# A change to a kernel

A Trainium2 kernel in raw Bass. Each change is traced through the code before it is run; then its result is given, and at the end why.

## The inputs

From the reference program:

~~~python
D_MODEL = 1024
BATCH = 1
SEQ = 1024
DEPTH = 1
D_MIX = D_MODEL
C_CONV = D_MIX // 2
V_HEAD = 64
N_HEADS = (D_MIX - C_CONV) // V_HEAD
QK_NOPE = 64
QK_ROPE = 32
QK_HEAD = QK_NOPE + QK_ROPE
Q_LORA = D_MODEL // 4
KV_LORA = D_MODEL // 8
CONV_K = 31
CONV_PAD = CONV_K // 2
D_FF = 256 * ((8 * D_MODEL // 3 + 255) // 256)
N_MOD = 9
W_IN_COLS = 2 * C_CONV + Q_LORA + KV_LORA + QK_ROPE
ROPE_THETA = 10000.0
Q_BLOCK = 128
EPS = 1e-6
kernel_name = "hybrid_conv_mla_macaron_adaln_encoder"
_drawn_inputs = setup_inputs
def setup_inputs(seed: int = 0) -> dict:
    key = jax.random.key(seed)
    ks = jax.random.split(key, 24)
    def w(k, shape, fan_in):
        return jax.random.normal(k, shape, jnp.float32) * (fan_in ** -0.5)
    def gain(k, shape):
        return 1.0 + 0.01 * jax.random.normal(k, shape, jnp.float32)
    def bias(k, shape):
        return 0.01 * jax.random.normal(k, shape, jnp.float32)
    L = DEPTH
    return {
        "x": jax.random.normal(ks[0], (BATCH, SEQ, D_MODEL), jnp.float32),
        "c": jax.random.normal(ks[1], (BATCH, D_MODEL), jnp.float32),
        "positions": jnp.broadcast_to(jnp.arange(SEQ, dtype=jnp.int32), (BATCH, SEQ)),
        "w_ada": w(ks[2], (L, D_MODEL, N_MOD * D_MODEL), D_MODEL),
        "b_ada": bias(ks[3], (L, N_MOD * D_MODEL)),
        "ffn1_wg": w(ks[4], (L, D_MODEL, D_FF), D_MODEL),
        "ffn1_wu": w(ks[5], (L, D_MODEL, D_FF), D_MODEL),
        "ffn1_wd": w(ks[6], (L, D_FF, D_MODEL), D_FF),
        "w_in": w(ks[7], (L, D_MODEL, W_IN_COLS), D_MODEL),
        "g_q_lat": gain(ks[8], (L, Q_LORA)),
        "g_kv_lat": gain(ks[9], (L, KV_LORA)),
        "w_q_up": w(ks[10], (L, Q_LORA, N_HEADS * QK_HEAD), Q_LORA),
        "w_kv_up": w(ks[11], (L, KV_LORA, N_HEADS * (QK_NOPE + V_HEAD)), KV_LORA),
        "g_q_head": gain(ks[12], (L, QK_HEAD)),
        "g_k_head": gain(ks[13], (L, QK_HEAD)),
        "conv_w": w(ks[14], (L, CONV_K, 1, C_CONV), CONV_K),
        "conv_b": bias(ks[15], (L, C_CONV)),
        "g_conv_ln": gain(ks[16], (L, C_CONV)),
        "b_conv_ln": bias(ks[17], (L, C_CONV)),
        "w_out": w(ks[18], (L, D_MIX, D_MODEL), D_MIX),
        "ffn2_wg": w(ks[19], (L, D_MODEL, D_FF), D_MODEL),
        "ffn2_wu": w(ks[20], (L, D_MODEL, D_FF), D_MODEL),
        "ffn2_wd": w(ks[21], (L, D_FF, D_MODEL), D_FF),
        "g_final": gain(ks[22], (L, D_MODEL)),
    }
def setup_inputs(seed=0):
    import zlib
    import numpy as np
    out = dict(_drawn_inputs(seed))
    spreads = {}
    factors = {'b_ada': 4.855,
     'g_q_lat': 8.0,
     'g_kv_lat': 8.0,
     'g_q_head': 8.0,
     'g_k_head': 8.0,
     'conv_b': 8.0,
     'g_conv_ln': 8.0,
     'b_conv_ln': 8.0,
     'g_final': 5.628}
    for name, (base, spread) in spreads.items():
        noise = np.random.default_rng([zlib.crc32(name.encode()), seed]).standard_normal(out[name].shape)
        drawn = base * np.exp(spread * noise) if base else spread * noise
        out[name] = __import__('jax').numpy.asarray(drawn.astype(out[name].dtype))
    for name, factor in factors.items():
        out[name] = (out[name] * factor).astype(out[name].dtype)
    return out
~~~

## The kernel

This version passes the check below. Parts that the changes do not touch are left out, as marked.

~~~python
from contextlib import ExitStack
import numpy as np
import concourse.bass as bass
from concourse import mybir
from concourse.alu_op_type import AluOpType as ALU
ACT = mybir.ActivationFunctionType
AX_X = mybir.AxisListType.X
F32 = mybir.dt.float32
F32R = mybir.dt.float32r
I32 = mybir.dt.int32
P = 128
HALF = 512
# ... lines 13 to 15 left out
def build(nc, A, out):
    D = A["x"].shape[2]
    S = A["x"].shape[1]
    FF = A["ffn1_wg"].shape[2]
    KC = D // P
# ... lines 21 to 35 left out
    N_MOD = A["w_ada"].shape[2] // D
    SH1, S1, G1, SHM, SMX, GM, SH2, S2, G2 = range(N_MOD)
# ... lines 38 to 50 left out
    with ExitStack() as ctx:
        def sem(name):
            return ctx.enter_context(nc.semaphore(name))
        def region(size, *variants):
            made = []
            for v in variants:
                with ExitStack() as inner:
                    used = 0
                    for name, shape, dt in v:
                        used += int(np.prod(shape[1:])) * 4
                        made.append(inner.enter_context(nc.sbuf_tensor(name, shape, dt)))
                    assert used <= size, (v, used, size)
            ctx.enter_context(nc.sbuf_tensor(f"region_{made[0].name}", [P, size // 4], F32))
            return made
        def sb(name, shape, dt=F32):
            return ctx.enter_context(nc.sbuf_tensor(name, shape, dt))
        KB = 1024
        ident = sb("ident", [P, P])
        ones = sb("ones", [P, P])
        CC = CH // P
        V_BADA, V_C = 0, N_MOD * KC
# ... lines 72 to 74 left out
        NV = V_GKV + KVL // P
        vect = sb("vect", [P, NV])
        silu_c = sb("silu_c", [P, KC])
        modc = sb("modc", [P, N_MOD * KC])
# ... lines 79 to 85 left out
        HC = KC // 2
        FORM = [P, 2, HC, HALF]
# ... lines 88 to 105 left out
        W1, ring, PX, PW, E0, E1, sq, rt = region(
            32 * KB, [("W1", [P, CPG, 2, 2, KC, P], F32R)],
            [("ring", [P, 8, 2, HC, P], F32R)],
# ... lines 109 to 113 left out
        PT, R3m, XS, _xs4, ada_first, _xs5, third_c, T2, T3, wl, czh, czl, qkT, _x4, mixT = region(
            32 * KB, [("PT", [P, 2, 2, 2, HALF], F32R), ("R3m", [P, NT, HALF], F32)], [("XS", [P, NT, D], F32)],
            [("_xs4", [P, THALF, D], F32), ("ada_first", [P, KC, 2, 2 * P], F32)],
            [("_xs5", [P, THALF, D], F32), ("third_c", [P, HC, 2, 3 * P], F32)],
# ... lines 118 to 123 left out
        def block_rows(st, c):
            if st < 2:
                return (ada_first, ada_wide)[st][:, c]
            of, first = (third_a, 0) if c < 2 else (third_b, 2) if c < HC else (third_c, HC)
            return of[:, c - first]
        BLOCK_KC = ((0, 1), (2, 3, 4), (5, 6, 7))
# ... lines 130 to 141 left out
        ada_raw, ada_acc, grow, _r8, third_b, B12, adat, lata, cwr, posr, posf, posc, zz, pp, gm_row = region(
            16 * KB, [("ada_raw", [P, 2, D], F32), ("ada_acc", [P, D], F32), ("grow", [P, D], F32)],
# ... lines 144 to 149 left out
            [("pp", [P, 2, S], F32), ("gm_row", [P, D], F32)])
        tmp = sb("tmp", [P, 2, HALF])
        ps = ctx.enter_context(nc.psum_tensor("ps", [P, 8, HALF], F32))
        MISC = 7
# ... lines 154 to 156 left out
        consts = sem("consts")
        vec_tr = sem("vec_tr")
        vec_ok = sem("vec_ok")
        silu_ok = sem("silu_ok")
        ada01_in = [[sem(f"ada_block{st}_in{half}") for half in range(2)] for st in range(3)]
        first_step, first_sum, first_col = sem("first_step"), sem("first_sum"), sem("first_col")
        acc_used = sem("acc_used")
# ... lines 164 to 170 stand in the diff
        h_dram = nc.dram_tensor("h_saved_rows", (P, NT, D), F32).ap()
        class Sems:
            pass
        sumsq, mean_sq, rms_inv, scaled = sem("sumsq"), sem("mean_sq"), sem("rms_inv"), sem("scaled")
        turned, modulated, x_hi, x_lo = sem("turned"), sem("modulated"), sem("x_hi"), sem("x_lo")
        class Norm:
            def __init__(self, before, banks, forms):
# ... lines 178 to 180 left out
                self.t_forms = before // 2 * 4 * HC
# ... lines 182 to 185 left out
            def place(self, u):
                h, i = divmod(u, KC)
                return h, i, i // 2 + HC * (i % 2) if self.forms and h == 1 else i
            def cut(self, h, kc):
                i = kc if h == 0 or not self.forms else 2 * (kc % HC) + kc // HC
# ... lines 191 to 235 left out
        ns[2].aside = grow[:]
# ... lines 237 to 276 left out
        def act_hi_gu(e, f, g, c, gate_free, ms=(0, 1)):
            for m in ms:
                raw = (rawg, rawu)[m]
                e.wait_ge(*(f.g_in, f.u_in)[m](g * 16 + 16))
                if m == 0 and gate_free is not None:
                    e.wait_ge(*f.gu_mm(gate_free))
                e.activation(W1[:, c, m, HI], raw[:, :, c * P:(c + 1) * P], ACT.Copy).then_inc(f.gu_hi.sem, 1)
# ... lines 284 to 293 left out
        def x_form(h, kc, xx):
            return ((B11, B21), (B12, B22))[h][kc // HC][:, xx, kc % HC]
        def pe_gateup(e, f, n, g, first=False, after={}, ahead=KC, x_at=x_old, bank_free=None):
            for s, (c, h) in enumerate(FIRST_STEPS if first else STEPS):
                if not (first and s < 2):
                    e.wait_ge(*f.mul(g * 4 + s - 1))
                for m in range(2):
                    e.wait_ge(*f.gu_lo(g * (2 * CPG) + (2 * c + m + 1)))
                    bank = 2 * (s % 2) + m
                    if bank_free is not None and s < 2:
# ... lines 304 to 347 left out
        def quadrant(M, c, j):
            return (rawg, rawu)[M % 2][:, j * HC:(j + 1) * HC, c * P:(c + 1) * P]
        def summed(n):
            return sums[:, n].rearrange("p (k j) -> p k j", j=P)
        def left_source(M, k):
            return {K_P1: (quadrant(M, 0, 0), 0), K_P2: (quadrant(M, 0, 1), 0), K_P3: (summed(2), 3), K_P6: (summed(1), 2),
                    K_P7: (summed(3), 4), K_P5: (summed(0), 1), K_P4: (quadrant(M, 1, 1), 0)}[k]
        def wait_raw(e, f, M):
            e.wait_ge(*(f.g_in, f.u_in)[M % 2](16 * (M // 2 + 1)))
        def dve_first_sum(e, f, n, s):
            a11, a12, a21, a22 = (quadrant(FIRST_M, c, j) for c in range(2) for j in range(2))
            a, b, op, need = ((a21, a22, ALU.add, 0), (summed(0), a11, ALU.subtract, 1), (a12, summed(1), ALU.subtract, 2),
                              (a11, a21, ALU.subtract, 0))[s]
            if s == 0:
                wait_raw(e, f, FIRST_M)
                e.wait_ge(t_lo, n.t_forms + 2 * HC)
            if need:
                e.wait_ge(*f.w_sum(need))
            e.tensor_tensor(summed(s), a, b, op).then_inc(f.w_sum.sem, 1)
        def pool_sums(e, f, n, M):
            a11, a12, a21, a22 = (quadrant(M, c, j) for c in range(2) for j in range(2))
            wait_raw(e, f, M)
            e.wait_ge(t_lo, n.t_forms + 2 * HC)
            done = (M - FIRST_M) * 4
            for s, (a, b, op, need, freed) in enumerate(((a21, a22, ALU.add, 0, K_P5), (summed(0), a11, ALU.subtract, 1, K_P6),
                                                         (a12, summed(1), ALU.subtract, 2, K_P3),
# ... lines 374 to 378 left out
                e.tensor_tensor(summed(s), a, b, op).then_inc(f.w_sum.sem, 1)
        def act_left_hi(e, f, M, k):
# ... lines 381 to 389 left out
            e.activation(ring[:, n % RING, HI], src, ACT.Copy).then_inc(f.w_hi.sem, 1)
# ... lines 391 to 398 left out
        def pe_product(e, f, n, M, k):
            place = product(M, k) - 1
            e.wait_ge(*f.w_lo(place + 1))
            if M == FIRST_M:
# ... lines 403 to 406 left out
                elif k >= K_P6:
                    e.wait_ge(t_lo, n.t_forms + (2 * HC + 2 * (k - K_P6 + 1) if f is fs[0] else 4 * HC))
# ... lines 409 to 417 left out
        def act_first(e, f, M):
# ... lines 419 to 423 left out
            e.activation(tmp[:, M % 2], ps[:, product_bank(M, K_P1)], ACT.Copy).then_inc(f.w_first.sem, 1)
# ... lines 425 to 430 left out
        def dve_out(e, f, M, what):
# ... lines 432 to 436 left out
            def slot(what):
# ... lines 438 to 442 left out
                elif f is fs[0]:
                    e.wait_ge(t_lo, 4 * HC)
# ... lines 445 to 471 left out
        def pool_hidden_sums(e, f, n, g, parts):
            if g == 0:
# ... lines 474 to 476 left out
                e.wait_ge(t_lo, n.t_forms + 4 * HC)
# ... lines 478 to 567 left out
        def act_cut(e, f, n):
# ... lines 569 to 574 left out
            e.activation(pair(f, n)[:, 0, HI], left_raw(n), ACT.Copy).then_inc(f.cut_hi.sem, 1)
            wait_right(e, f, n)
            e.activation(pair(f, n)[:, 1, HI], right_raw(n), ACT.Copy).then_inc(f.cut_hi.sem, 1)
# ... lines 578 to 598 left out
        def act_p1(e, f, t):
            e.wait_ge(*f.step_mm(GROUPS))
            e.activation(ub(t), bank_of(J_P1, t), ACT.Copy).then_inc(f.p_first.sem, 1)
# ... lines 602 to 606 left out
        def dve_result(e, f, what, t):
# ... lines 608 to 634 left out
            else:
                place = {"C11": ob, "C12": ob, "C22": wb, "C21": ub}[what[:3]](t)
                h = int(what[2]) - 1
                cols = slice(h * HALF, (h + 1) * HALF)
                if what[3] == "*":
                    e.wait_ge(*f.p_out(p_made(what[:3], t)))
                    ins = e.tensor_tensor(place, place, grow[:, cols], ALU.mult)
                else:
# ... lines 643 to 646 left out
                    ins = e.tensor_tensor(H[:, tile, cols], H[:, tile, cols], place, ALU.add)
                    if what in ("C12+", "C21+"):
                        ins.then_inc(f.added.sem, 1)
                    elif f is fs[1] and what == "C22+" and tile == LAST_TILE:
# ... lines 651 to 694 left out
        def down_bank_free(e, f, j, t):
# ... lines 696 to 698 left out
            elif j == J_P2:
                if t == 0:
                    e.wait_ge(*f.w_out(out_made(LAST_M, "C21")))
                if t == 3:
                    e.wait_ge(mod_ok, N_MOD - 1)
# ... lines 704 to 729 left out
        def act_square(e, n, t):
# ... lines 731 to 733 left out
            e.activation(n.aside if aside else n.rows(t), H[:, t], ACT.Square, accum_out=stat[:, t:t + 1])\
                .then_inc(sumsq, 1)
        def act_scale_row(e, n, t):
            e.wait_ge(rms_inv, n.tiles + t + 1)
            e.activation(n.rows(t), H[:, t], ACT.Copy, scale=stat[:, 2 * NT + t:2 * NT + t + 1]).then_inc(scaled, 1)
        def act_norm(e, n, shift, scale, ready, before_unit, before_rows, before_second=None):
# ... lines 740 to 754 left out
            if before_second is not None:
# ... lines 756 to 759 left out
        def t_source(n, p):
            x = (sums, SG if n.tiles == 0 else late)[p // 2]
            return base[:, p], x[:, 2 * (p % 2)], x[:, 2 * (p % 2) + 1], base[:, HC + p]
# ... lines 763 to 772 left out
        def act_hi_t(e, n, p):
            for i, (to, src) in enumerate(zip(T_ORDER, t_source(n, p))):
                e.wait_ge(t_add, n.t_forms + 4 * p + i + 1)
                e.activation(to[:, HI, p], src, ACT.Copy).then_inc(t_hi, 1)
# ... lines 777 to 781 left out
        def act_hi_late(e, n, i):
            for p in (2, 3):
                e.wait_ge(t_add, n.t_forms + 4 * p + i + 1)
                e.activation(T_ORDER[i][:, HI, p], t_source(n, p)[i], ACT.Copy).then_inc(t_hi, 1)
        def dve_lo_late(e, n, place):
            i = BY_FORM[place]
            for a, p in enumerate((2, 3)):
                e.wait_ge(t_hi, n.t_forms + 2 * HC + 2 * place + a + 1)
# ... lines 790 to 799 left out
        def pe_turn_unit(e, n, u):
# ... lines 801 to 806 left out
            for j in range(THALF):
                mm = e.transpose(ps[:, banks[i % len(banks)], j * P:(j + 1) * P],
                                 n.rows(h * THALF + j)[:, kc * P:(kc + 1) * P], ident[:])
            mm.then_inc(turned, 1)
# ... lines 811 to 815 left out
        def act_modulate(e, n, shift, scale, u):
            h, i, kc = n.place(u)
            e.wait_ge(turned, n.units + u + 1)
            if not n.forms and u >= 2:
                e.wait_ge(x_lo, n.units + u - 1)
            e.activation(modulated_at(n, u), ps[:, n.banks[h][i % len(n.banks[h])]], ACT.Identity,
                         bias=modc[:, shift * KC + kc:shift * KC + kc + 1],
                         scale=modc[:, scale * KC + kc:scale * KC + kc + 1]).then_inc(modulated, 1)
# ... lines 824 to 832 left out
        def sp_ada_piece(e, v, kc):
            if v == G1 and kc < 2:
                e.wait_ge(*fs[0].gu_mm(4))
            else:
                e.wait_ge(ada_step, v * KC + kc - 1)
            e.dma_start(ada_raw[:, kc % 2], ada_d[:, kc, v * D:(v + 1) * D]).then_inc(ada_in[kc % 2], 16)
        def dve_ada_piece(e, v, kc, src=None):
            if src is None:
                src = ada_raw[:, kc % 2]
                e.wait_ge(ada_in[kc % 2], (v - 2) * (16 * KC // 2) + (kc // 2) * 16 + 16)
            if kc == 0:
                if not isinstance(v, int) or v > SHM:
                    e.wait_ge(mod_ok, v - 1)
                elif v == SHM:
                    e.wait_ge(col_half, 2)
                elif v > 0:
                    e.wait_ge(acc_used, v)
                e.tensor_scalar(ada_acc[:], src, silu_c[:, kc:kc + 1], None, ALU.mult).then_inc(ada_step, 1)
            else:
                e.wait_ge(ada_step, v * KC + kc)
                e.scalar_tensor_tensor(out=ada_acc[:], in0=src, scalar=silu_c[:, kc:kc + 1], in1=ada_acc[:],
                                       op0=ALU.mult, op1=ALU.add).then_inc(ada_step, 1)
        BLOCKS = len(BLOCK_KC)
# ... lines 856 to 859 left out
        def dve_block_step(e, st, c):
            n = st * KC + c
            if c % HC == 0:
                e.wait_ge(ada01_in[st][c // HC], 64 if (st, c) == (2, 0) else 32)
# ... lines 864 to 872 left out
            if n == BLOCKS * KC - 1:
                ins.then_inc(ada_step, 2 * KC)
            else:
                ins.then_inc(first_step, 1)
        def pe_block_sum(e, st):
            if st < BLOCKS - 1:
                e.wait_ge(first_step, (st + 1) * KC)
            else:
                e.wait_ge(ada_step, 2 * KC)
            for v in range(2):
                for j, kc in enumerate(BLOCK_KC[st]):
                    at = (v * len(BLOCK_KC[st]) + j) * P
                    col = v * KC + kc
                    mm = e.matmul(ps[:, MISC, col:col + 1], acc_of(st)[:, at:at + P], ones[:, 0:1], start=True, stop=True)
            if st < BLOCKS - 1:
                mm.then_inc(first_sum, 1)
            else:
                mm.then_inc(acc_used, 2)
        def dve_block_column(e, st):
            if st < BLOCKS - 1:
                e.wait_ge(first_sum, st + 1)
            else:
                e.wait_ge(acc_used, 2)
            kcs = slice(BLOCK_KC[st][0], BLOCK_KC[st][-1] + 1)
            of_block = [x[:, 0:2 * KC].rearrange("p (v k) -> p v k", k=KC)[:, :, kcs] for x in (modc, ps[:, MISC], vect)]
            ins = e.tensor_tensor(*of_block, ALU.add)
            if st < BLOCKS - 1:
                ins.then_inc(first_col, 1)
            else:
                ins.then_inc(mod_ok, 2)
        def pe_gate1_half(e, h):
            if h == 0:
                e.wait_ge(ada_step, G1 * KC + KC)
                e.wait_ge(mod_ok, 2)
# ... lines 907 to 937 stand in the diff
            for h in range(2):
                e.tensor_copy(row[:, h * HALF:(h + 1) * HALF], ps[:, ROW_BANKS[h]]).then_inc(row_ok, 1)
        def dve_half_row(e, f):
            e.tensor_scalar(grow[:], grow[:], 0.5, None, ALU.mult).then_inc(f.row_half.sem, 1)
        def ada_of(f, g):
            v = G1 + g - 2
            return v if f is fs[0] and 2 <= g and v < N_MOD else None
        def made_in(f, g):
            return ada_of(f, g - 1)
# ... lines 947 to 949 left out
        def sp_ffn(e, f, w, rows):
            e.wait_ge(*f.gu_lo(2 * CPG))
            e.dma_start(rawg[:], w[0][:, :, GW:2 * GW]).then_inc(f.g_in.sem, 16)
            if f is fs[0]:
# ... lines 954 to 962 left out
            if f is fs[0]:
                e.wait_ge(*f.gu_mm(4))
                e.dma_start(grow[:], A["b_ada"][:, G1 * D:(G1 + 1) * D].broadcast_to([P, D])).then_inc(g1_in, 16)
            else:
                e.wait_ge(t_lo, 8 * HC)
                e.dma_start(rawu[:], w[1][:, :, GW:2 * GW]).then_inc(f.u_in.sem, 16)
            for g in range(1, GROUPS):
                v = ada_of(f, g)
                for m in range(2):
# ... lines 972 to 984 left out
                    pieces = ((0, 1, 2, 3, 4, 5), (6, 7))[m] if v is not None else ()
# ... lines 986 to 995 left out
                for kc in range(2) if ada_of(f, g + 1) is not None else ():
# ... lines 997 to 1042 left out
        def act_hi_x(e, n, u):
            h, i, kc = n.place(u)
            e.wait_ge(modulated, n.units + u + 1)
            e.activation(x_form(h, kc, HI), modulated_at(n, u), ACT.Copy).then_inc(x_hi, 1)
# ... lines 1047 to 1050 left out
        def act_start(e, f, n):
# ... lines 1052 to 1054 left out
            def weights(c, m):
                e.wait_ge(*(f.g_in, f.u_in)[m](16))
                e.activation(W1[:, c, m, HI], (rawg, rawu)[m][:, :, c * P:(c + 1) * P], ACT.Copy).then_inc(f.gu_hi.sem, 1)
            def units(several):
                for u, after in zip(several, several[1:] + (None,)):
                    if u == several[0]:
                        act_modulate(e, n, SH1, S1, u)
                    if after is not None:
                        act_modulate(e, n, SH1, S1, after)
                    act_hi_x(e, n, u)
            def block(st):
                if st < BLOCKS - 1:
                    e.wait_ge(first_col, st + 1)
                else:
                    e.wait_ge(mod_ok, 2)
# ... lines 1070 to 1103 left out
        def dve_start(e, f, n):
# ... lines 1105 to 1116 left out
            steps(0, 0, HC)
            e.wait_ge(vec_tr, 2)
            e.tensor_copy(vect[:, V_CB:NV], ps[:, REST_BANK, V_CB:NV]).then_inc(vec_ok, 1)
            e.wait_ge(small_in, FIRST_SMALL)
            e.tensor_scalar(gains[0:QK, 0:1], gains[0:QK, 0:1], float(QK) ** -0.5, None, ALU.mult).then_inc(vec_ok, 1)
            steps(0, HC, KC)
# ... lines 1123 to 1125 left out
            steps(1, 0, HC)
# ... lines 1127 to 1130 left out
            steps(1, HC, KC)
# ... lines 1132 to 1169 left out
        def pe_start(e, f, n):
# ... lines 1171 to 1189 left out
            def turn_second(i):
                if i == HC - 1:
                    e.wait_ge(mod_ok, 2)
                elif i < HC:
                    e.wait_ge(modulated, n.units + KC - 2 + i)
                pe_turn_unit(e, n, KC + i)
            for kc in range(2, KC):
                if kc == KC - 1:
                    for i in range(HC):
# ... lines 1199 to 1209 left out
            for c in range(CPG):
                for i in range(KC):
                    kc = n.place(KC + i)[2]
                    if c == 0:
                        if i + HC < KC:
                            turn_second(i + HC)
# ... lines 1216 to 1221 left out
        def act_ffn(e, f, n):
            if f is fs[1]:
                act_first_group(e, f, n)
            for M in range(FIRST_M, LAST_M + 1):
                gate = M % 2 == 0
                for k in range(PRODUCTS_OF):
                    if k == 0 and not gate:
# ... lines 1229 to 1234 stand in the diff
                        act_gate(e, f, M, "C22")
                        act_gate(e, f, M, "C12")
                    if M < LAST_M:
                        act_left_hi(e, f, M + 1, k)
                    elif k == PRODUCTS_OF - 1:
                        for n in range(4):
                            act_cut(e, f, n)
# ... lines 1242 to 1257 left out
                dve_lo_t(e, n, p)
            for k in range(K_P6, PRODUCTS_OF):
                dve_left_lo(e, f, FIRST_M, k)
        def dve_ffn(e, f, n):
            (dve_start_group if f is fs[0] else dve_first_group)(e, f, n)
            for M in range(FIRST_M, LAST_M + 1):
                g, m = divmod(M, 2)
# ... lines 1265 to 1284 stand in the diff
                    if k == 0 and M > FIRST_M:
                        dve_out(e, f, M - 1, "C21")
                    for what in ((), (), ("C11",), (), ("U2",), ("V",), ("C22", "W", "C12"))[k]:
                        dve_out(e, f, M, what)
                    if M < LAST_M:
# ... lines 1290 to 1295 stand in the diff
            e.wait_ge(*f.row_half(1))
        def pool_ffn(e, f, n):
            if f is fs[1]:
                pool_sums(e, f, n, FIRST_M)
            for M in range(FIRST_M, LAST_M + 1):
                if M < LAST_M:
                    pool_sums(e, f, n, M + 1)
                if M == FIRST_M:
# ... lines 1304 to 1314 left out
        def pe_ffn(e, f, n):
            for M in range(FIRST_M, LAST_M + 1):
                g, m = divmod(M, 2)
                made = made_in(f, g)
                for k in range(PRODUCTS_OF):
                    if f is fs[1] and M == ROW_M and product_bank(M, k) == ROW_BANKS[1]:
                        e.wait_ge(row_ok, 4)
# ... lines 1322 to 1332 stand in the diff
        def at(i, m):
            return (i + m // NU, m % NU)
        def pe_max(e, i, m, p, start=False):
            i, m = at(i, m)
            hp, h = divmod(m, NH)
            t = h * THALF + p
            if start:
# ... lines 1340 to 1351 left out
        def dve_max(e, i, m, p, start=False):
            i, m = at(i, m)
# ... lines 1354 to 1357 left out
        def pe_max_row(e, i, m, first=False):
            i, m = at(i, m)
# ... lines 1360 to 1366 left out
            for p in range(THALF):
                mm = e.transpose(ps[:, MISC, p * P:(p + 1) * P], negmax[:, m % 2, p:p + 1].broadcast_to([P, P]), ident[:])
            mm.then_inc(m_row, 1)
        def act_max(e, i, m):
            i, m = at(i, m)
            hp, h = divmod(m, NH)
            e.wait_ge(m_row, i * 4 + (m + 1))
            e.activation(qkT[QK:AUG, hp, 0, HI, h * HALF:(h + 1) * HALF], ps[0:1, MISC], ACT.Copy).then_inc(m_ok, 1)
# ... lines 1375 to 1404 left out
        def act_pv_copy(e, i, m):
# ... lines 1406 to 1408 left out
            e.activation(grow[:, 0:HALF], ps[:, 6], ACT.Copy).then_inc(pv_copied, 1)
        def dve_pv_recip(e, i, m, third):
# ... lines 1411 to 1413 left out
            e.reciprocal(grow[0:VH, HALF + a:HALF + b], grow[VH:2 * VH, a:b]).then_inc(pv_rec, 1)
        def dve_pv_scale(e, i, m):
# ... lines 1416 to 1419 left out
            e.tensor_tensor(dst, grow[0:VH, 0:HALF], grow[0:VH, HALF:D], ALU.mult).then_inc(pv_out, 1)
        def act_v(e, i, hp, first=False):
# ... lines 1422 to 1424 left out
            e.activation(vs[:, hp, :, 0:VH], vn[:, :, bass.ds(hd, 1), :].rearrange("p t a d -> p t (a d)"), ACT.Copy)\
                .then_inc(v_ok, 1)
        FIRST_HEAD = (0, 2, 1, 3)
        FIRST_BANKS = (3, 2, MISC, 6)
        def head_unit(n, first):
            return (FIRST_HEAD[n], FIRST_BANKS[n]) if first else (n, MISC)
        def pe_turn_head(e, i, hp, n, first=False):
# ... lines 1432 to 1439 left out
            for k in range(THALF):
                mm = e.transpose(ps[0:QK, bank, k * P:(k + 1) * P], slot[:, 1 - u // 2, (u % 2) * THALF + k], ident[:])
# ... lines 1442 to 1444 left out
        def act_head_unit(e, i, hp, n, first=False):
# ... lines 1446 to 1448 left out
            e.activation(qkT[0:QK, hp_, m, HI, tok], ps[0:QK, bank], ACT.Copy, scale=gains[0:QK, m:m + 1])\
# ... lines 1450 to 1460 left out
        def pool_inv_rms(e, t, heads=(0, NHD)):
# ... lines 1462 to 1464 left out
            r, ms, power = (of_heads(x, slice(t, t + 1), *heads)
                            for x in (rqk, qs, mhalf[:].unsqueeze(1).broadcast_to([P, NT, 2 * NHD])))
            e.tensor_tensor(r, ms, power, ALU.pow).then_inc(qk_rstd, 1)
        def pool_late_inv_rms(e, a, b, done):
            for t in range(LATE, NT):
                r, ms, power = (of_heads(x, slice(t, t + 1), a, b)
                                for x in (rqk, qs, mhalf[:].unsqueeze(1).broadcast_to([P, NT, 2 * NHD])))
# ... lines 1472 to 1475 left out
        def pool_slot_k(e, hd, tiles, r):
            n = tiles.stop - tiles.start
            e.tensor_tensor(slot[:, 1, tiles, 0:NOPE], kn[:, tiles, bass.ds(hd, 1), :].rearrange("p t a d -> p t (a d)"),
                            r.broadcast_to([P, n, NOPE]), ALU.mult)
            return e.tensor_tensor(slot[:, 1, tiles, NOPE:QK], kr[:, tiles], r.broadcast_to([P, n, ROPE]), ALU.mult)
        def pool_slot_q(e, hd, tiles, r):
            n = tiles.stop - tiles.start
            return e.tensor_tensor(slot[:, 0, tiles], qn[:, tiles, bass.ds(hd, 1), :].rearrange("p t a d -> p t (a d)"),
                                   r.broadcast_to([P, n, QK]), ALU.mult)
# ... lines 1485 to 1508 left out
        def act_prod(e, i, n, first):
# ... lines 1510 to 1512 left out
            e.activation(prod[:, n % 2], ac[:, c, bass.ds(i * TT + k, S)], ACT.Copy,
# ... lines 1514 to 1533 left out
        def dve_tap0(e, c, count):
            e.tensor_scalar(cv[:, c], ac[:, c, 0:S], cw[:, c, 0:1], vect[:, V_CB + c:V_CB + c + 1], ALU.mult, ALU.add)\
# ... lines 1536 to 1542 left out
        def pe_ln_mean(e, h):
# ... lines 1544 to 1549 left out
            e.matmul(ps[:, MISC], ones[:], pp[:, 0, h * HALF:(h + 1) * HALF], start=True, stop=True).then_inc(ln_mm, 1)
# ... lines 1551 to 1580 left out
        def act_ln_swish(e, h):
            tok = slice(h * HALF, (h + 1) * HALF)
            for c in range(CC):
                e.wait_ge(ln_dve, 3 + c)
                e.activation(cv[:, c, tok], cv[:, c, tok], ACT.Silu, bias=vect[:, V_LB + c:V_LB + c + 1],
                             scale=vect[:, V_LG + c:V_LG + c + 1]).then_inc(ln_act, 1)
        WO_HI_AT = {(1, 3): (0,), (2, 0): (1,), (2, 2): (2,), (3, 0): (3,), (3, 1): (4,), (3, 2): (5,)}
        WO_LO_AT = {(1, 3): (0,), (2, 0): (1,), (2, 2): (2,), (3, 0): (3,), (3, 1): (4,), (3, 2): (5,)}
        def pool_wo_scale(e, c):
            e.wait_ge(wo_in[c % 2], 16 * (c // 2 + 1))
            e.tensor_tensor(wor[:, c % 2], wor[:, c % 2], gm_row[:], ALU.mult).then_inc(wo_scaled, 1)
        def act_wo_hi(e, c):
# ... lines 1593 to 1599 left out
            e.activation(wo[:, c, HI], wor[:, c % 2], ACT.Copy).then_inc(wo_hi, 1)
# ... lines 1601 to 1620 left out
        def _(e):
# ... lines 1622 to 1663 left out
            e.wait_ge(mod_ok, N_MOD - 1)
# ... lines 1665 to 1672 left out
            for m, g in enumerate(("g_q_head", "g_k_head")):
                e.dma_start(grot[:, m], A[g][:, NOPE:QK].broadcast_to([P, ROPE])).then_inc(grot_in, 16)
# ... lines 1675 to 1698 left out
            def final_row(n):
                if n == 6 * GROUPS:
                    e.wait_ge(*f.cut_lo(2 * 5 * GROUPS))
                    e.dma_start(gfin, A["g_final"].broadcast_to([P, D])).then_inc(gfin_in, 16)
# ... lines 1703 to 1715 left out
        def _(e):
            e.memset(gains[:], 1.0)
            e.memset(vec[:], 0.0).then_inc(consts, 1)
            e.memset(ident[:], 0.0).then_inc(consts, 1)
# ... lines 1720 to 1722 left out
            e.memset(ones[:], 1.0).then_inc(consts, 1)
# ... lines 1724 to 1783 left out
        def _(e):
# ... lines 1785 to 1792 left out
            e.activation(silu_c[:], vect[:, V_C:V_C + KC], ACT.Silu).then_inc(silu_ok, 1)
# ... lines 1794 to 1800 left out
            def columns_made(u):
                if u == 0:
                    e.wait_ge(mod_ok, N_MOD + 1)
# ... lines 1804 to 1806 left out
            def mixer_starts(j, g):
# ... lines 1808 to 1822 left out
                elif j == J_P4 and g >= 7:
                    if g == 7:
                        e.wait_ge(mod_ok, N_MOD + 1)
# ... lines 1826 to 1846 left out
            for b in range(2):
                sigmoid(b)
                e.wait_ge(lat_in[b], 16)
                e.activation(wl[:, HI, :, b * NZ:(b + 1) * NZ], (lata, latb)[b][:], ACT.Copy).then_inc(wl_hi, 1)
# ... lines 1851 to 1857 left out
            for t in range(NT):
# ... lines 1859 to 1867 left out
                e.activation(tmp[:, 0, 0:QL], b[:, 0:QL], ACT.Square, accum_out=zstat[:, t:t + 1]).then_inc(z_sq, 1)
# ... lines 1869 to 1872 left out
            for v in range(6):
                e.wait_ge(z_turned, v + 1)
                c, h = divmod(v, 2)
                e.activation(CZ[HI][:, c, h * HALF:(h + 1) * HALF], ps[:, 4 + v % 3], ACT.Copy).then_inc(z_hi, 1)
            sigmoid(5)
            e.wait_ge(up_scaled, QL // P)
            e.activation(wq[:, HI], wqr[:, :, 0:NHD * QK], ACT.Copy).then_inc(up_hi, 1)
            e.wait_ge(up_scaled, QL // P + 1)
            e.activation(wkv[:, HI], wkr, ACT.Copy).then_inc(up_hi, 1)
# ... lines 1882 to 1885 left out
            for t in range(NT):
# ... lines 1887 to 1896 left out
                e.activation(qn[:, t].rearrange("p (b h) d -> p b (h d)", b=2), ps[:, b:b + 2, 0:NHD // 2 * QK], ACT.Copy,
                             scale=zstat[:, 4 * NT + t:4 * NT + t + 1]).then_inc(up_out, 1)
                kv = ps[:, b + 2:b + 4].rearrange("p b (h d) -> p (b h) d", d=NOPE + VH)
                e.activation(kn[:, t], kv[:, :, 0:NOPE], ACT.Copy, scale=zstat[:, 5 * NT + t:5 * NT + t + 1]).then_inc(kn_out, 1)
                e.activation(vn[:, t], kv[:, :, NOPE:NOPE + VH], ACT.Copy, scale=zstat[:, 5 * NT + t:5 * NT + t + 1])\
# ... lines 1902 to 1911 left out
            for u in range(4):
                act_head_unit(e, 0, 0, u, True)
                if u == 1:
                    e.activation(stat[:, 3 * NT:3 * NT + 1], ones[:, 0:1], ACT.Exp)
            e.activation(qkT[QK:AUG, :, 1, HI], ones[QK:AUG, 0:1].unsqueeze(2).broadcast_to([1, 2, S]), ACT.Copy).then_inc(k_ones, 1)
# ... lines 1917 to 1963 left out
            def final_square(t):
# ... lines 1965 to 1967 left out
                e.activation(XS[:, THALF + t % 2], H[:, t], ACT.Square, accum_out=stat[:, t:t + 1]).then_inc(sumsq, 1)
# ... lines 1969 to 1979 left out
            e.activation(XS[:, THALF + 1, HALF:D], H[:, LAST_TILE, HALF:D], ACT.Square, accum_out=stat[:, TAIL_SUM]).then_inc(tail_act, 1)
# ... lines 1981 to 1986 left out
            e.activation(XS[:, THALF + 1, 0:HALF], H[:, LAST_TILE, 0:HALF], ACT.Square, accum_out=stat[:, LAST_TILE:NT]).then_inc(sumsq, 1)
            e.wait_ge(tail_dve, TAIL_GAINED)
            e.wait_ge(rms_inv, FINAL + NT)
            e.activation(H[:, LAST_TILE, HALF:D], H[:, LAST_TILE, HALF:D], ACT.Copy, scale=stat[:, 2 * NT + LAST_TILE:3 * NT])\
                .then_inc(tail_act, 1)
        @block.vector
        def _(e):
            e.wait_ge(vec_tr, 1)
            e.tensor_copy(vect[:, 0:V_CB], ps[:, MISC, 0:V_CB]).then_inc(vec_ok, 2)
            e.wait_ge(vec_ok, 2)
            scale_cols = vect[:, S1 * KC:(S1 + 1) * KC]
# ... lines 1998 to 2003 left out
            e.wait_ge(mod_ok, N_MOD - 1)
            for v in (SMX, S2):
                e.tensor_scalar(modc[:, v * KC:(v + 1) * KC], modc[:, v * KC:(v + 1) * KC], 1.0, None, ALU.add)\
                    .then_inc(mod_ok, 1)
# ... lines 2008 to 2043 left out
            link(e.tensor_copy(posc[:], ps[:, MISC, 0:NT]))
            e.wait_ge(h_saved, 16 * NT)
            e.tensor_copy(cw[:, :, 0:CONV_K], ps[:, MISC, 64:64 + 32 * CC].rearrange("p (c k) -> p c k", k=32)[:, :, 0:CONV_K])\
# ... lines 2047 to 2049 left out
            link(e.tensor_tensor(trig[:, 0], posc[:].unsqueeze(2).broadcast_to([P, NT, ROPE]),
                                 trig[:, 2, 0:1].broadcast_to([P, NT, ROPE]), ALU.mult))
# ... lines 2052 to 2072 left out
            dve_tap0(e, 0, conv)
            dve_tap0(e, 1, conv)
            dve_conv(e, 1, 14)
            glu(4)
            for v in range(6):
                e.wait_ge(z_hi, v + 1)
                c, h = divmod(v, 2)
# ... lines 2080 to 2086 stand in the diff
                e.tensor_scalar(w, w, vect[:, V_GQ + c:V_GQ + c + 1], None, ALU.mult).then_inc(up_scaled, 1)
            e.wait_ge(up_in[1], 16)
            e.tensor_scalar(wkr, wkr, vect[:, V_GKV:V_GKV + 1], None, ALU.mult).then_inc(up_scaled, 1)
            glu(5)
            e.wait_ge(up_hi, 1)
            e.tensor_tensor(wq[:, LO], wqr[:, :, 0:NHD * QK], wq[:, HI].bitcast(F32), ALU.subtract).then_inc(up_lo, 1)
            e.wait_ge(up_hi, 2)
# ... lines 2094 to 2097 left out
            dve_row_copy(e, 0, gm_row)
# ... lines 2099 to 2109 left out
            link(e.tensor_tensor(kr[:], kr[:], grot[:, 1:2].broadcast_to([P, NT, ROPE]), ALU.mult))
# ... lines 2111 to 2117 left out
            def rotate_q(t, stage):
                rot = qn[:, t, :, NOPE:QK]
                pair = rot.rearrange("p h (s d) -> p h s d", s=2)
                by = [c[:, t:t + 1].unsqueeze(2).broadcast_to([P, NHD, 2, RH]) for c in (cos, sin)]
                to = [rt[:, 2 * n:2 * n + 2, t].rearrange("p s h d -> p h s d") for n in range(2)]
                if stage == 0:
                    e.tensor_tensor(rot, rot, grot[:, 0:1].broadcast_to([P, NHD, ROPE]), ALU.mult).then_inc(rot_step, 1)
# ... lines 2125 to 2132 left out
            for t in range(NT):
# ... lines 2134 to 2146 left out
                e.tensor_tensor(qs[:, t, NHD:2 * NHD], qs[:, t, NHD:2 * NHD], krs[:, t:t + 1].broadcast_to([P, NHD]),
# ... lines 2148 to 2158 left out
            def unit(i, m, first, last):
                for p in range(THALF):
# ... lines 2161 to 2167 left out
                    if last and m == 2 and p == 3:
                        dve_pv_recip(e, *at(i, m - 1), 2)
# ... lines 2170 to 2174 left out
                    if not (first and m < 2):
                        if p == 3:
                            dve_pv_scale(e, *at(i, m - 1))
                        elif not (last and m == 2 and p == 2):
                            dve_pv_recip(e, *at(i, m - 1), p)
# ... lines 2180 to 2248 left out
            def tail_ahead():
                t = THALF - 1
                e.wait_ge(*f.p_out(p_made("V", t)))
                e.tensor_tensor(ub(t), ub(t), grow[:, 0:HALF], ALU.mult).then_inc(tail_dve, 1)
# ... lines 2253 to 2256 left out
            def tail_rest():
# ... lines 2258 to 2260 left out
                e.tensor_tensor(ub(t), bank_of(J_P4, t), grow[:, 0:HALF], ALU.mult).then_inc(tail_dve, 1)
# ... lines 2262 to 2276 left out
        def _(e):
            e.wait_ge(consts, 5)
            e.wait_ge(vec_in, 16 * 2)
            e.transpose(ps[:, MISC, 0:V_CB], vec[0:V_CB], ident[0:V_CB, 0:V_CB]).then_inc(vec_tr, 1)
            e.wait_ge(small_in, FIRST_SMALL)
            e.transpose(ps[:, REST_BANK, 0:NV], vec[0:NV], ident[0:NV, 0:NV]).then_inc(vec_tr, 1)
# ... lines 2283 to 2298 left out
            def small_turns():
                e.wait_ge(small_in, FIRST_SMALL + 32)
                e.wait_ge(pos_ok, 1)
                for c in range(CC):
                    e.transpose(ps[:, MISC, 64 + 32 * c:64 + 32 * c + CONV_K], cwr[0:CONV_K, c * P:(c + 1) * P],
                                ident[0:CONV_K, 0:CONV_K])
                e.transpose(ps[:, MISC, 0:NT], posf[:], ident[0:NT, 0:NT]).then_inc(pos_ok, 1)
# ... lines 2306 to 2317 left out
            def turn_latents():
                e.wait_ge(z_sq, 2 * NT)
                for v in range(6):
                    c, h = divmod(v, 2)
                    if v >= 3:
                        e.wait_ge(z_lo, v - 2)
                    for k in range(THALF):
                        mm = e.transpose(ps[:, 4 + v % 3, k * P:(k + 1) * P], zz[:, h * THALF + k, c * P:(c + 1) * P],
                                         ident[:])
# ... lines 2327 to 2333 stand in the diff
                b = 4 * (t % 2)
                if t == 1:
                    e.wait_ge(row_ok, 2)
                if t >= 2:
                    e.wait_ge(up_out, 2 * t - 2)
                tok = slice(t * P, (t + 1) * P)
                for h in range(2):
# ... lines 2341 to 2418 left out
def kernel(**inputs):
# ... lines 2420 to 2423 left out
    for name in _INS:
        a = np.ascontiguousarray(inputs[name])
        arrays[f"in_{name}"] = a
        A[name] = nc.dram_tensor(f"in_{name}", a.shape, mybir.dt.from_np(a.dtype), kind="ExternalInput").ap()
# ... lines 2428 to 2431 left out
~~~

## The check

Each version is built for the chip and then run in the instruction-level simulator with its race detector on. The run must end, and the outputs must be finite and agree with the reference within bounds. A version can fail by a data race, a semaphore race, a deadlock, NaN or inf, wrong values, a read of memory that it has not written, or a refusal by the build. The simulator fills memory that was never written with NaN and refuses most reads of bytes that still belong to an earlier tile.

## Change 1, to the kernel above

~~~diff
--- before.py
+++ after.py
@@ -164,7 +164,7 @@
         col_half = sem("col_half")
         mod_ok = sem("mod_ok")
         ada_step = sem("ada_step")
-        row_src = sem("row_src")
+        ada_half = sem("ada_half")
         row_mm = sem("row_mm")
         row_ok = sem("row_ok")
         final_out = sem("final_out")
@@ -907,31 +907,41 @@
             else:
                 e.wait_ge(col_half, h)
             e.matmul(ps[:, MISC], ones[:], ada_acc[:, h * HALF:(h + 1) * HALF], start=True, stop=True).then_inc(acc_used, 1)
-        def pe_ada_sum(e, v):
-            e.wait_ge(ada_step, v * KC + KC)
-            if v == SHM:
-                e.wait_ge(col_half, 2)
+        def pe_ada_turn(e, v, h):
+            if h == 0:
+                e.wait_ge(ada_step, v * KC + KC)
+                if v == SHM:
+                    e.wait_ge(col_half, 2)
+                else:
+                    e.wait_ge(mod_ok, v - 1)
             else:
-                e.wait_ge(mod_ok, v - 1)
-            for j in range(KC):
-                mm = e.matmul(ps[:, MISC, j:j + 1], ada_acc[:, j * P:(j + 1) * P], ones[:, 0:1], start=True, stop=True)
-            mm.then_inc(acc_used, 2)
+                e.wait_ge(ada_half, 2 * (v - SHM) + 1)
+            for j in range(HC):
+                at = (h * HC + j) * P
+                mm = e.transpose(ps[:, MISC, j * P:(j + 1) * P], ada_acc[:, at:at + P], ident[:])
+            mm.then_inc(acc_used, 1)
+        def act_ada_sum(e, v, h):
+            e.wait_ge(acc_used, 2 * v - 1 + h)
+            for j in range(HC):
+                col = v * KC + h * HC + j
+                turned = ps[:, MISC, j * P:(j + 1) * P]
+                summed = e.activation(turned, turned, ACT.Copy, accum_out=modc[:, col:col + 1])
+            summed.then_inc(ada_half, 1)
         def dve_ada_column(e, v):
-            e.wait_ge(acc_used, 2 * v)
+            e.wait_ge(ada_half, 2 * (v - SHM) + 2)
             cols = slice(v * KC, (v + 1) * KC)
-            e.tensor_tensor(modc[:, cols], ps[:, MISC, 0:KC], vect[:, cols], ALU.add).then_inc(mod_ok, 1)
+            e.tensor_tensor(modc[:, cols], modc[:, cols], vect[:, cols], ALU.add).then_inc(mod_ok, 1)
         def dve_gate1_row(e, h):
             e.wait_ge(acc_used, 2 * G1 + h - 1)
             half = grow[:, h * HALF:(h + 1) * HALF]
             e.tensor_tensor(half, ps[:, MISC], half, ALU.add).then_inc(col_half, 1)
-        def dve_row_diag(e, v, row=grow):
-            e.tensor_tensor(row[:].rearrange("p (k j) -> p k j", k=KC), ident[:].unsqueeze(1).broadcast_to([P, KC, P]),
-                            modc[:, v * KC:(v + 1) * KC].unsqueeze(2).broadcast_to([P, KC, P]), ALU.mult).then_inc(row_src, 1)
         ROW_BANKS = (MISC, 4)
-        def pe_row(e, r, row=grow):
-            e.wait_ge(row_src, r + 1)
+        def pe_row(e, v):
+            e.wait_ge(mod_ok, N_MOD - 1)
             for h in range(2):
-                mm = e.matmul(ps[:, ROW_BANKS[h]], ones[:], row[:, h * HALF:(h + 1) * HALF], start=True, stop=True)
+                for j in range(HC):
+                    col = v * KC + h * HC + j
+                    mm = e.transpose(ps[:, ROW_BANKS[h], j * P:(j + 1) * P], modc[:, col:col + 1].broadcast_to([P, P]), ident[:])
             mm.then_inc(row_mm, 1)
         def dve_row_copy(e, r, row=grow):
             e.wait_ge(row_mm, r + 1)
@@ -1229,6 +1239,8 @@
                         act_gate(e, f, M - 1, "C21")
                     if k == 1:
                         act_first(e, f, M)
+                    if gate and k in (1, 2) and made_in(f, M // 2) not in (None, G1):
+                        act_ada_sum(e, made_in(f, M // 2), k - 1)
                     if gate and k == 2:
                         act_gate(e, f, M, "C11")
                     if gate and k == 6:
@@ -1265,20 +1277,16 @@
                 pieces = {(0, 3): (0,), (0, 4): (1,), (0, 5): (2,), (0, 6): (3,), (1, 0): (4,), (1, 1): (5,), (1, 2): (6,),
                           (1, 3): (7,)} if ada_of(f, g) is not None else {}
                 for k in range(PRODUCTS_OF):
-                    made = made_in(f, g) if m == 0 and k in (1, 2, 3) else None
-                    if made == G1 and k < 3:
+                    made = made_in(f, g) if m == 0 and k < 6 else None
+                    if made == G1 and 0 < k < 3:
                         if k == 1:
                             e.wait_ge(g1_in, 16)
                         dve_gate1_row(e, k - 1)
                         if k == 2:
                             e.wait_ge(col_half, 2)
                             dve_half_row(e, f)
-                    elif made not in (None, G1) and k == 3:
-                        dve_ada_column(e, made)
                     if f is fs[1] and M == ROW_M:
-                        if k == 0:
-                            dve_row_diag(e, G2)
-                        elif k == 2:
+                        if k == 2:
                             dve_row_copy(e, 1)
                             e.wait_ge(row_ok, 4)
                             dve_half_row(e, f)
@@ -1290,6 +1298,8 @@
                         dve_left_lo(e, f, M + 1, k)
                     elif k >= 4:
                         dve_cut(e, f, k - 4)
+                    if made not in (None, G1) and k == 5:
+                        dve_ada_column(e, made)
                     for kc in pieces.get((m, k), ()):
                         dve_ada_piece(e, ada_of(f, g), kc)
             dve_out(e, f, LAST_M, "C21")
@@ -1322,11 +1332,11 @@
                     pe_product(e, f, n, M, k)
                     if m == 0 and k < 2 and made == G1:
                         pe_gate1_half(e, k)
-                    elif (m, k) == (0, 1) and made is not None:
-                        pe_ada_sum(e, made)
+                    elif m == 0 and k in (1, 2) and made not in (None, G1):
+                        pe_ada_turn(e, made, k - 1)
                     if f is fs[1] and M == ROW_M and k == 1:
                         e.wait_ge(*f.w_out(out_made(ROW_M - 1, "V")))
-                        pe_row(e, 1)
+                        pe_row(e, G2)
         NU = 2 * NH
         TURNS = NHD // 2
         AUG = QK + 1
@@ -2080,7 +2090,6 @@
                 tok = slice(h * HALF, (h + 1) * HALF)
                 e.tensor_tensor(CZ[LO][:, c, tok], ps[:, 4 + v % 3], CZ[HI][:, c, tok].bitcast(F32), ALU.subtract)\
                     .then_inc(z_lo, 1)
-            dve_row_diag(e, GM, gm_row)
             e.wait_ge(up_in[0], 16)
             for c in range(QL // P):
                 w = wqr[:, c, 0:NHD * QK]
@@ -2327,7 +2336,7 @@
                     mm.then_inc(z_turned, 1)
             pe_gateup(e, U, n, 1, after={0: turn_latents})
             e.wait_ge(z_lo, 6)
-            pe_row(e, 0, gm_row)
+            pe_row(e, GM)
             e.wait_ge(up_lo, 2)
             e.wait_ge(*U.mul(8))
             for t in range(NT):
~~~

### Trace

1. Hunks in the diff's order.
 - Semaphore `row_src` goes, `ada_half` comes.
 - `pe_ada_sum` (8 matmuls into `ps[:, MISC, 0:8]`, `acc_used` +2) becomes `pe_ada_turn(v, h)`: four transposes filling MISC's 512 columns, `acc_used` +1 per half.
 - New `act_ada_sum(v, h)`: four ACT copies in place on MISC with `accum_out` into `modc`, `ada_half` +1.
 - `dve_ada_column` waits on `ada_half` and reads `modc` instead of PSUM.
 - `dve_row_diag` goes; `pe_row(v)` transposes broadcast `modc` columns into banks MISC and 4 after `mod_ok` ≥ 8.
 - `act_ffn`: `act_ada_sum` at k = 1, 2 of gate M.
 - `dve_ffn`: the G2 diagonal goes; `dve_ada_column` moves from k == 3 to k == 5, placed just before the pieces loop.
 - `pe_ffn`: turns at k = 1, 2, and `pe_row(e, G2)`.
 - Mixer: GM diagonal goes, `pe_row(e, GM)`.

2. Constants. `SH1, S1, G1, SHM, SMX, GM, SH2, S2, G2 = range(N_MOD)` gives G1 = 2, SHM = 3, SMX = 4, GM = 5, G2 = 8; KC = 8, HC = 4. `ada_of(fs[0], g)` = g for 2 ≤ g ≤ 8, and `made_in(f, g)` = g − 1 for 3 ≤ g ≤ 9. So group 4 finishes v = 3 while starting v = 4.

3. Do the `acc_used` counts still meet? The block sum gives 2, the two gate-1 halves bring 3 and 4 (`dve_gate1_row` waits 2·2+h−1 = 3, 4). For v = 3 the turns bring 5 and 6; `act_ada_sum` waits `2 * v - 1 + h` = 5, 6. For v = 8: 15, 16. These agree.

4. Do the `ada_half` counts meet? v = 3: the sums bring 1, 2; turn h = 1 waits `2 * (v - SHM) + 1` = 1, the column waits 2. v = 4: 3, 4; waits 3 and 4. v = 8: 11, 12. Agreed. So half 1 of the turn overwrites MISC only after ACT has finished half 0.

5. Are the new operands legal? The transposes take F32 `ada_acc` and `ident` from SBUF and write a 128-column F32 piece each, four filling the 2 KiB bank. `act_ada_sum` reads and writes F32 PSUM from ScalarE, which the Trainium skill's PSUM page permits, and its accumulator column is in SBUF. The broadcast transpose source has the form already used by `negmax[...].broadcast_to([P, P])`. Values: transposing a 128×128 block and summing each row along the free axis gives the per-column sum over partitions, which is what the ones matmul gave.

6. Is MISC shared safely at v = 3? Turn h = 0 waits `col_half` 2, raised by `dve_gate1_row` after its MISC reads. Later values wait `mod_ok` ≥ v − 1, raised after the preceding column, itself behind `ada_half`. PE and ACT therefore do not overlap there.

7. Now the moved column. What must precede each DVE wait on `mod_ok`? `dve_ada_piece` at kc == 0 holds `if not isinstance(v, int) or v > SHM: e.wait_ge(mod_ok, v - 1)`. The printed schedule is `(0, 3): (0,), (0, 4): (1,), (0, 5): (2,), ...`, so piece kc = 0 is issued at m = 0, k = 3, on DVE. It is unchanged.

8. What is `mod_ok` then? `dve_block_column` adds 2 for v = 0, 1. Each `dve_ada_column` adds 1, for v = 3 to 8, ending at 8 = N_MOD − 1, the value that several waits name; v = 2 adds none. So `mod_ok` reaches 3 only through `dve_ada_column(3)`. The later +1 increments for SMX and S2 stand behind `e.wait_ge(mod_ok, N_MOD - 1)`, so they cannot supply it.

9. Group 3 by hand: v = 3, made = G1. At k = 1, 2 the gate rows raise `col_half` to 2; at k = 3 piece (3, 0) takes the `v == SHM` branch and waits `col_half` 2. It passes. Pieces 1 to 3 follow at k = 4, 5, 6, and 4 to 7 in m = 1 at k = 0 to 3. `ada_step` reaches 3·8+8 = 32.

10. Group 4 by hand: m = 0, made = 3, v = 4. PE at k = 1, 2 turns v = 3 and ACT sums it, so `ada_half` can reach 2. DVE at k = 3: `if made not in (None, G1) and k == 5` is false, then the pieces loop issues `dve_ada_piece(e, 4, 0)`, which waits `mod_ok` ≥ 3. `mod_ok` is 2. The increment to 3 is `dve_ada_column(e, 3)`, issued at k = 5 of this same group, behind that wait in the same vector stream.

11. Could something let DVE pass? The new column stands before the pieces loop only within k == 5; k = 3 is an earlier trip of `for k in range(PRODUCTS_OF)`. Both are emitted in one `@block.vector` stream, in program order. The old code had the column in the k == 3 branch ahead of the pieces, which satisfied the wait. Group 4 exists: FF = 2816, with step slices of GW leaving far more than 4 groups, since ada runs up to g = 8. The wait therefore has no satisfier. PE then stalls too, since products need DVE's `dve_left_lo` and outputs.

12. Remaining places, briefly. `pe_row(e, GM)` writes MISC and bank 4 behind `z_lo` 6; DVE's earlier `posc` and `cw` reads of MISC precede that in its queue. `dve_row_copy` is unchanged and waits `row_mm`. For G2, `pe_row` keeps the `w_out` wait, and `grow` is overwritten only by the copy at k = 2. No leftover use of `row_src` is printed; some ranges are left out.

13. Weighing. No earlier data fault is found in groups 1 to 3. The certain fault on every schedule is the vector queue at group 4, k = 3, waiting for `mod_ok` 3 while its sole increment sits two trips later in that queue. The forecast is a deadlock.

Verdict before the run: it deadlocks (chance of passing: 3 in 100).

### Result

The version deadlocked.

~~~text
DeadlockException: Deadlock detected!
simulate(): machine quiescent with 33 timeline(s) still parked — deadlock:
  core 0 I-11362: parked on SemWait { wait: SyncWait { sync_type: semaphore, id: 152, ant_name: Some("ffn_w_out"), wait_mode: sem_ge_imm, wait_value: Some(48), wait_reg: None }, receive_overhead_ns: 29 }
  core 0 I-1411: parked on SemWait { wait: SyncWait { sync_type: semaphore, id: 149, ant_name: Some("ffn_w_lo"), wait_mode: sem_ge_imm, wait_value: Some(55), wait_reg: None }, receive_overhead_ns: 35 }
  core 0 I-184: parked on SemWait { wait: SyncWait { sync_type: semaphore, id: 127, ant_name: Some("ada_step"), wait_mode: sem_ge_imm, wait_value: Some(33), wait_reg: None }, receive_overhead_ns: 0 }
  core 0 I-3100: parked on SemWait { wait: SyncWait { sync_type: semaphore, id: 15
~~~

## Trying a fix

Steps 8 to 10 found this fault. The cut message's first lines fit: `ada_step` 33 is `sp_ada_piece(e, 4, 2)`, whose count needs piece (4, 0). That DVE piece waits `mod_ok` 3, which only `dve_ada_column(e, 3)`, moved behind it to k == 5, supplies.

~~~diff
--- before.py
+++ after.py
@@ -1299,5 +1299,5 @@
                     elif k >= 4:
                         dve_cut(e, f, k - 4)
-                    if made not in (None, G1) and k == 5:
+                    if made not in (None, G1) and k == 3:
                         dve_ada_column(e, made)
                     for kc in pieces.get((m, k), ()):
~~~

At k == 3 the column again precedes piece 0, so `mod_ok` reaches `v - 1` before it is awaited, and `ada_acc` is overwritten only after both turns. The new risk is that DVE now waits for ACT's second sum and PE's turn at k = 2. The printed waits of those need only earlier DVE work, and the counts are unchanged. Left-out bank waits and a fault hidden later, in the row broadcasts, keep some doubt. Chance of passing: 84 in 100.

The patched version passed the check.

The run confirms that the column at k == 3 lets the vector queue go on and that the left-out bank waits close no new cycle; the patched version was not run on a chip. It cures the fault and keeps the turns, the ACT sums and the row transposes. It gives up the change's later column, and with it DVE's two further trips before the wait for ACT's second sum. The guard in `dve_ada_piece` is another place to mend.

## Why change 1 failed

A queue that runs in order cannot pass a wait whose sole remaining increment stands later in that same queue. The rule comes from the code's order plus the Trainium skill, whose PSUM page calls the VectorE queue strict FIFO; a chip would hang too (not run). Before the change, the column at k == 3 stood ahead of the piece and so protected its wait.

The trace in hindsight. Step 10 decided it, with the count supplied by step 8 (2 + 6 = 8). The numbers recount correctly, `acc_used` 5 and 6, `ada_half` 1 to 12 and FF = 2816 included.

Step 12 is false in "`grow` is overwritten only by the copy at k = 2": `dve_half_row` in the same k == 2 branch also writes `grow[:]`. Nothing in the verdict rests on it.

The message shows `ada_step` still below 33, which fits the last count of step 9, 32. The run of the patched version raises no objection to the turns, the in-place ACT sums or the two `pe_row` calls. Steps 11 and 12 rested partly on left-out lines, for the group count and for `row_src`.

To carry over. When a change moves an incrementing instruction later in an engine's program, list the waits in the same engine's stream between the old place and the new one that need the increment, on that semaphore or through another engine, and check the counts with real values. A wait that guards a buffer may name the event that frees the buffer or a later one, as long as the awaited increment does not itself stand behind the wait.
